# A change to a kernel

A Trainium2 kernel in raw Bass. Each change is traced through the code before it is run; then its result is given, and at the end why.

## The inputs

From the reference program:

~~~python
D_MODEL = 1024
BATCH = 1
SEQ = 512
DEPTH = 1
PLE_DIM = 256
EPS = 1e-6
GLA_HEADS = 4
GLA_DK = D_MODEL // 2 // GLA_HEADS
GLA_DV = D_MODEL // GLA_HEADS
GLA_RANK = 16
GLA_TAU = 16.0
GLA_CHUNK = 64
GLA_QK_W = GLA_HEADS * GLA_DK
GLA_V_W = GLA_HEADS * GLA_DV
ATT_GROUPS = ((128, 1), (512, 4), (2048, 16))
ATT_HEADS_PER_GROUP = 4
ATT_HEAD_DIM = 128
N_ATT_GROUPS = len(ATT_GROUPS)
N_ATT_HEADS = N_ATT_GROUPS * ATT_HEADS_PER_GROUP
ATT_W = ATT_HEADS_PER_GROUP * ATT_HEAD_DIM
ATT_BLOCK = 128
REL_BUCKETS = 32
REL_MAX_DIST = 2048
D_FF = 4 * D_MODEL
NEG_INF = -1e30
SPLIT_SIZES = (GLA_QK_W, GLA_QK_W, GLA_V_W, GLA_V_W, GLA_RANK,
               N_ATT_GROUPS * 3 * ATT_W, 2 * D_MODEL)
IN_COLS = sum(SPLIT_SIZES)
DEPTH_2 = 2
CHUNK = 64
A_HEADS = 4
A_WIDTH = D_MODEL
A_HEAD_DIM = A_WIDTH // A_HEADS
CONV_WIDTH = 4
B_HEADS = 8
B_WIDTH = D_MODEL
B_HEAD_DIM = B_WIDTH // B_HEADS
SB_BLOCK = 128
POOL_WINDOWS = (2, 4, 8, 16)
C_GROUPS = len(POOL_WINDOWS)
def setup_inputs(seed=0):
    out = dict(first_inputs(seed))
    for name, value in second_inputs(seed + 1).items():
        if name != "x":
            out[name + "_2"] = value
    return out
def setup_inputs(seed=0):
    import zlib
    import numpy as np
    out = dict(_drawn_inputs(seed))
    spreads = {}
    factors = {'ln1': 2.82,
     'b_a': 2.754,
     'gla_gn': 5.937,
     'ln3': 200.0,
     'post_norm_g_2': 2.889,
     'bias_i_2': 64.0,
     'head_norm_g_2': 4.201,
     'ln2': 7.067,
     'p': 3.075,
     'w_pp': 3.098,
     'w_pg': 4.45}
    for name, (base, spread) in spreads.items():
        noise = np.random.default_rng([zlib.crc32(name.encode()), seed]).standard_normal(out[name].shape)
        drawn = base * np.exp(spread * noise) if base else spread * noise
        out[name] = __import__('jax').numpy.asarray(drawn.astype(out[name].dtype))
    for name, factor in factors.items():
        out[name] = (out[name] * factor).astype(out[name].dtype)
    return out
~~~

## The kernel

This version passes the check below. Parts that the changes do not touch are left out, as marked.

~~~python
from contextlib import ExitStack
import numpy as np
import concourse.bass as bass
from concourse import mybir
F32 = mybir.dt.float32
F32R = mybir.dt.float32r
U32 = mybir.dt.uint32
ACT = mybir.ActivationFunctionType
ALU = mybir.AluOpType
AX = mybir.AxisListType.X
P = 128
SEQ = 512
MT = SEQ // P
D = 1024
KD = D // P
NCOL = 512
# ... lines 17 to 23 left out
REL_BUCKETS, REL_MAX_DIST = 32, 2048
D_FF, PLE = 4 * D, 256
LSTM_HEADS, LSTM_HD, CONV = 4, 256, 4
LO_AT = 32
SB_HEADS = 8
POOL_WINDOWS = (2, 4, 8, 16)
# ... lines 30 to 33 left out
KEYS = (2 * P, P, P)
# ... lines 35 to 37 left out
    half = REL_BUCKETS // 2
# ... lines 39 to 59 left out
def plan_slabs(W):
    slabs = []
    def slab(name, w, col, row=0, rows=D, banks=MT):
# ... lines 63 to 109 left out
    for at, name in enumerate(("lstm_k", "lstm_v")):
# ... lines 111 to 113 left out
    for at, name in enumerate(("lstm_o", "lstm_z")):
        for i in range(2):
            slab(name, w_ab, (3 + at) * D + i * NCOL)
    for half in range(2):
        for at, name in enumerate(("sb_q", "sb_k", "sb_v")):
# ... lines 119 to 128 left out
    def pool_mix(g):
# ... lines 130 to 139 left out
    first = bank0 = used0 = 0
    filled = [0] * 4
    for at, s in enumerate(slabs):
        s.at, s.first, s.bank0, s.used0, s.end = at, first, bank0, used0, bank0 + s.banks
# ... lines 144 to 152 left out
def two_blocks(nc, W, out):
    slabs = plan_slabs(W)
    by_name = {}
# ... lines 156 to 160 left out
    with ctx:
        def sb(name, shape, dt=F32):
            return ctx.enter_context(nc.sbuf_tensor(name, shape, dt))
        def sem(name):
            return ctx.enter_context(nc.semaphore(name))
# ... lines 166 to 185 left out
        cols = sb("cols", [P, 140])
# ... lines 187 to 189 left out
        rstd = sb("rstd", [P, 16])
        scale = sb("scale", [P, MT])
# ... lines 192 to 198 left out
        lstm_den = sb("lstm_den", [P, 16])
        lstm_m = sb("lstm_m", [LSTM_HEADS, MT + 1])
# ... lines 201 to 205 left out
        def view(at, *shape):
            n = int(np.prod(shape))
            assert at + n <= ARENA, (at, shape)
            v = arena[:, at:at + n]
            names = "abc"[:len(shape)]
            if len(shape) == 1:
                return v
            return v.rearrange(f"p ({' '.join(names)}) -> p {' '.join(names)}", **{c: k for c, k in zip(names, shape)})
# ... lines 214 to 229 left out
        ln1_row, ln2_row, pre1_row = view(8192, D), view(20480, D), view(4096, D)
# ... lines 231 to 248 left out
        lstm_q, lstm_k = view(0, KD, SEQ), view(4096, KD, SEQ)
        conv_raw = view(8192, 4, SEQ)
        lstm_v, k_wa = view(8192, MT, LSTM_HEADS * (LSTM_HD + 1)), view(12304, MT, D)
        lstm_c = view(16400, 2 * LSTM_HEADS, LSTM_HD + 1)
# ... lines 253 to 262 stand in the diff
        sb_q, sb_k = [view(8192, 4, SEQ), view(4096, 4, SEQ)], [view(10240, 4, SEQ), view(6144, 4, SEQ)]
        sb_v, sb_o = [view(12288, MT, SEQ), view(14336, MT, SEQ)], view(0, MT, D)
        sb_l, sb_at = view(16384, 2, SEQ), view(17408, 2, SEQ)
        sb_gate = view(12288, MT, SEQ)
        y, y_gain = view(8192, MT, D), view(0, MT, D)
        post_row = [view(16384, D), view(17408, D)]
        odd_z = view(0, 16, SEQ)
# ... lines 270 to 272 left out
        LN3, GN, HN, BA, PS, CONV_AT = 0, 8, 16, 24, 28, 44
# ... lines 274 to 278 left out
        proj_full, proj_free = sem("proj_full"), sem("proj_free")
# ... lines 280 to 293 left out
        x_final, x_half = sem("x_final"), sem("x_half")
# ... lines 295 to 310 left out
        lstm_if_copied, lstm_f_moved = sem("lstm_if_copied"), sem("lstm_f_moved")
        lstm_f_ready, lstm_l1 = sem("lstm_f_ready"), sem("lstm_l1")
# ... lines 313 to 319 stand in the diff
        lstm_gated, ya_ready = sem("lstm_gated"), sem("ya_ready")
# ... lines 321 to 323 left out
        pre1_loaded = sem("pre1_loaded")
# ... lines 325 to 339 left out
        ALL = slice(0, MT)
        def tile(m):
            return slice(m, m + 1)
# ... lines 343 to 371 left out
        LOOP_SLABS = slabs[first_up.at:first_up.at + 6]
# ... lines 373 to 444 left out
            def step(ins):
                steps[0] += 1
                ins.then_inc(pool_step, 1)
                pool.wait_ge(pool_step, steps[0])
# ... lines 449 to 479 left out
        def _(act):
            steps = [0]
            def step(ins):
                steps[0] += 1
                ins.then_inc(act_step, 1)
                act.wait_ge(act_step, steps[0])
# ... lines 486 to 491 left out
            def prepare(end_):
                while prepared[0] < end_:
                    w_hi_of(prepared[0])
                    prepared[0] += 1
            def ahead(s):
                until = s
                while until.at + 1 < len(slabs) and (until is s or until.n == 0):
                    until = slabs[until.at + 1]
                prepare(s.first + s.n)
                prepare(min(until.first + until.n, s.first + s.n + RING - 2))
            def bank(s, c):
                act.wait_ge(proj_full, s.bank0 + c + 1)
                return proj[:, s.phys(c), :]
# ... lines 505 to 531 left out
            def sum_squares(src, m, half, what=0, scratch=None):
                col = (what * 2 + half) * MT + m
                return act.activation(squares[:, col if scratch is None else scratch, :], src[:, m, half * NCOL:(half + 1) * NCOL], ACT.Square,
                                      accum_out=stat[:, col:col + 1])
# ... lines 536 to 560 left out
            def own_root(src, s, m):
                act.wait_ge(proj_free, s.bank0 + m + 1)
                step(sum_squares(src, m, 1))
                root_of_rest(m, MT + m, 2 * MT + m).then_inc(root_ready, 1)
            def next_root(m):
                act.wait_ge(x_half, m + 1)
                step(sum_squares(x, m, 0, 1, scratch=m))
                step(mean_part(slice(2 * MT + m, 2 * MT + m + 1), slice(3 * MT + m, 3 * MT + m + 1)))
                act.wait_ge(x_final, MT + m + 1)
                step(sum_squares(x, m, 1, 1, scratch=MT + m))
                root_of_rest(MT + m, 3 * MT + m, 3 * MT + m).then_inc(root2_ready, 1)
            def token_hi(name, m, s=None):
                if s is not None:
                    act.wait_ge(proj_full, s.bank0 + m + 1)
                for b in range(2):
                    act.wait_ge(turned, TURN_AT[name] + 2 * m + b + 1)
                    act.copy(act_hi[:, 4 * b:4 * b + 4, m * P:(m + 1) * P],
                             work[:, 2 * (m % 2) + b, :].rearrange("p (k t) -> p k t", t=P)).then_inc(act_hi_ready, 1)
# ... lines 579 to 695 left out
            for h in range(ATT_HEADS):
# ... lines 697 to 699 left out
                act.copy(att_pt[0][:, 0:512], work[:, 0, :]).then_inc(pt_copied[0], 1)
                act.copy(att_pt[0][:, 512:7 * P], work[:, 1, 0:3 * P]).then_inc(pt_copied[0], 1)
            act.preload_act_table_set("sigmoid_and_others")
            for i, s in enumerate(by_name["mix_gate"]):
                ahead(s)
                for c in range(4):
                    act.activation(mix[:, 4 * i + c, :], bank(s, c), ACT.Sigmoid).then_inc(proj_free, 1)
# ... lines 707 to 711 left out
            ahead(by_name["att_out"][1])
            fill_hi("act", ACT_AT["mix"], KD, src=mix, ready=(mix_ready, lambda k: k + 1), k0=4)
            mixes = by_name["mix_out"]
            ahead(mixes[0])
            act.wait_ge(aux_ready, AUX_AT["att"] + 4)
# ... lines 717 to 729 stand in the diff
            def mlp_turned(full, n, par, n0):
                for c in range(4):
# ... lines 732 to 738 left out
            ups, downs = by_name["mlp_up"], by_name["mlp_down"]
# ... lines 740 to 742 left out
            s0 = LOOP_SLABS[0]
# ... lines 744 to 776 left out
            first, second = by_name["ple_gate"]
            prepare(by_name["ple_p"][1].first + by_name["ple_p"][1].n)
            half_squared(x, 1, (proj_free, downs[-1].bank0)).then_inc(sums_ready, 1)
# ... lines 780 to 782 left out
            for i, s in enumerate(by_name["ple_p"]):
                for m in range(MT):
                    act.copy(ple_pp[:, m, i * NCOL:(i + 1) * NCOL], bank(s, m)).then_inc(proj_free, 1)
                if i == 0:
                    fill_hi("act", ACT_AT["ln3"], KD, turn=TURN_AT["ln3"], gain=LN3, k0=4)
                    prepare(first.first + 6)
            def embedding_gate(s, m, n):
# ... lines 790 to 798 stand in the diff
            act.wait_ge(gate_scale_ready, 1)
# ... lines 800 to 829 stand in the diff
            prepare(by_name["lstm_q"][1].first + KD)
            act.wait_ge(lstm_f_ready, 1)
# ... lines 832 to 838 stand in the diff
            act.activation(row["emt"], row["emt"], ACT.Exp, scale=-1.0).then_inc(lstm_exps, 1)
# ... lines 840 to 854 stand in the diff
            v4 = lstm_v.rearrange("p m (h c) -> p m h c", h=LSTM_HEADS)
            for h in range(LSTM_HEADS):
                if h + 1 < LSTM_HEADS:
                    for s, j in heads_beside[h + 2]:
                        prepare(s.first + j + 1)
# ... lines 860 to 866 left out
                for s, j in heads_beside[h + 1]:
                    if j == s.n - 1:
                        i = by_name["lstm_v"].index(s)
                        for m in range(MT):
                            act.activation(v4[:, m, 2 * i:2 * i + 2, 0:LSTM_HD],
                                           bank(s, m).rearrange("p (h c) -> p h c", h=2), ACT.Copy,
                                           scale=even_r[:, m:m + 1]).then_inc(proj_free, 1)
# ... lines 874 to 947 left out
            for r in range(2):
                act.dma_start(post_row[r], bass.AP(W["post_norm_g_2"].tensor, r * D, [[0, P], [1, D]]))\
                   .then_inc(post_loaded, 16)
            act.dma_start(pre1_row, bass.AP(W["pre_norm_g_2"].tensor, D, [[0, P], [1, D]])).then_inc(pre1_loaded, 16)
# ... lines 952 to 965 stand in the diff
                ahead(s)
                for c in range(4):
                    act.activation(odd_z[:, 4 * i + c, :], bank(s, c), ACT.Silu).then_inc(proj_free, 1)
            def pool_hi_of(n):
                act.wait_ge(pool_done, n + 1)
                act.copy(aux(n % 8)[0], pooled[:, n % 4, :]).then_inc(aux_hi_ready, 1)
            for g, s in enumerate(by_name["pool_in"]):
                ahead(s)
                for c in range(4):
                    if g:
                        act.wait_ge(pool_done, 4 * (g - 1) + c + 1)
                    act.copy(pool_raw[:, c, POOL_PAD:PADDED], bank(s, c)).then_inc(proj_free, 1)
                if g + 1 == len(POOL_WINDOWS):
                    fill_hi("act", ACT_AT["mixa"], KD, src=odd_z, after=end("pool_in"),
# ... lines 980 to 990 stand in the diff
            ahead(by_name["odd_out0"][1])
            halves_squared(y, by_name["odd_out1"])
            for m in range(MT):
                own_root(y, by_name["odd_out1"][1], m)
        @block.vector
        def _(vec):
            steps = [0]
            def step(ins):
                steps[0] += 1
                ins.then_inc(vec_step, 1)
                vec.wait_ge(vec_step, steps[0])
            def bank(s, c):
                vec.wait_ge(proj_full, s.bank0 + c + 1)
                return proj[:, s.phys(c), :]
            def fill_lo(pair, base, n, turn=False, gain=None, src=None, k0=0):
                hi_sem, sem_ = (act_hi_ready, act_ready) if pair == "act" else (aux_hi_ready, aux_ready)
                for k in range(k0, n):
# ... lines 1008 to 1010 left out
                    if gain is None:
                        vec.tensor_tensor(lo, v, hi.bitcast(F32), ALU.subtract).then_inc(sem_, 1)
# ... lines 1013 to 1021 left out
            def token_scale(name, which=ALL):
                vec.wait_ge(root_ready, ROOT_AT[name] + which.start + 1)
                return vec.reciprocal(rstd[:, which], root[:, which])
            def second_scale(name, which=ALL):
                vec.wait_ge(root2_ready, SUMS2_AT[name] + which.start + 1)
                second = slice(MT + which.start, MT + which.stop)
                step(vec.reciprocal(rstd[:, second], root[:, second]))
            def add_to_x(s, i, m):
                xm = x[:, m, i * NCOL:(i + 1) * NCOL]
                vec.tensor_tensor(xm, xm, bank(s, m), ALU.add).then_inc(proj_free, 1)
            def normed(name, m, src, by, gains):
                for half in range(2):
                    h_ = slice(half * NCOL, (half + 1) * NCOL)
                    vec.scalar_tensor_tensor(normed_x[name][:, m, h_], src[:, m, h_], by, gains[:, h_], ALU.mult, ALU.mult)\
                       .then_inc(x_normed, 1)
            def token_lo(name, m):
                for b in range(2):
                    k, t = slice(4 * b, 4 * b + 4), slice(m * P, (m + 1) * P)
                    vec.wait_ge(act_hi_ready, ACT_AT[name] + 2 * m + b + 1)
                    vec.tensor_tensor(act_lo[:, k, t], work[:, 2 * (m % 2) + b, :].rearrange("p (k t) -> p k t", t=P),
                                      act_hi[:, k, t].bitcast(F32), ALU.subtract).then_inc(act_ready, 1)
# ... lines 1043 to 1203 left out
            def through_gate(s, first):
                for c in range(4):
                    t = mix[:, first + c, :]
                    vec.tensor_tensor(t, t, bank(s, c), ALU.mult).then_inc(proj_free, 1)
            def mixed(s, first):
                for c in range(4):
                    t, u = mix[:, first + c, :], mix[:, KD + first + c, :]
                    vec.wait_ge(proj_free, s.bank0 + c + 1)
                    vec.tensor_tensor(t, t, u, ALU.add).then_inc(mix_ready, 1)
# ... lines 1213 to 1218 left out
            through_gate(att1, KD + 4)
            mixed(att1, 4)
            fill_lo("act", ACT_AT["mix"], KD, src=mix, k0=4)
            mixes = by_name["mix_out"]
# ... lines 1223 to 1235 stand in the diff
                    vec.wait_ge(proj_free, full + (c + 1))
                    if n0 + c >= 2:
# ... lines 1238 to 1242 left out
                    vec.tensor_tensor(lo, relu_sq[:, c % 2, :], hi.bitcast(F32), ALU.subtract).then_inc(aux_ready, 1)
            def mlp_add(full, i):
                for m in range(MT):
                    xm = x[:, m, i * NCOL:(i + 1) * NCOL]
                    vec.wait_ge(proj_full, full + (m + 1))
                    vec.tensor_tensor(xm, xm, proj[:, m, :], ALU.add).then_inc(proj_free, 1)
# ... lines 1249 to 1267 left out
            token_scale("ln3").then_inc(gate_scale_ready, 1)
            fill_lo("act", ACT_AT["ln3"], KD, turn=True, gain=LN3, k0=4)
            def embedded(i, m):
                s, n = by_name["ple_gate"][i], i * MT + m
                part = slice(i * NCOL, (i + 1) * NCOL)
                vec.wait_ge(proj_free, s.bank0 + m + 1)
                g_, xm = ple_sig[:, n % 4, :], x[:, m, part]
                step(vec.tensor_tensor(g_, g_, ple_pp[:, m, part], ALU.mult))
                vec.tensor_tensor(xm, xm, g_, ALU.add).then_inc(ple_done, 1)
                vec.wait_ge(ple_done, n + 1)
                vec.tensor_tensor(normed_x["pre0"][:, m, part], xm, even_row[:, part], ALU.mult).then_inc(x_normed, 1)
            def final_gain(i, m):
                part = slice(i * NCOL, (i + 1) * NCOL)
# ... lines 1281 to 1295 stand in the diff
            vec.scalar_tensor_tensor(scale[:], stat[:, ALL], EPS, scale[:], ALU.mult, ALU.add).then_inc(scale_ready, 1)
            vec.wait_ge(root2_ready, 1)
# ... lines 1298 to 1302 left out
            for m in range(MT):
                vec.tensor_scalar(x[:, m, :], ple_pp[:, m, :], rstd[:, m:m + 1], None, ALU.mult).then_inc(x_final, 1)
            vec.wait_ge(r_row_full, 1)
            step(vec.tensor_copy(even_r_row, work[:, 0, :]))
            H = LSTM_HEADS
            def raw_rows(n):
                s = (by_name["lstm_q"] + by_name["lstm_k"])[n]
                for c in range(4):
                    if n:
                        vec.wait_ge(conv_done, 4 * (n - 1) + c + 1)
                    vec.tensor_tensor(conv_raw[:, c, :], bank(s, c), even_r_row, ALU.mult).then_inc(proj_free, 1)
            def convolve(n, c):
                at, i = n // 2, n % 2
                s = (by_name["lstm_q"] + by_name["lstm_k"])[n]
                u, o_ = conv_raw[:, c, :], (lstm_q, lstm_k)[at][:, 4 * i + c, :]
# ... lines 1318 to 1324 stand in the diff
                    if back < CONV - 1:
                        step(ins)
# ... lines 1327 to 1345 stand in the diff
            step(vec.tensor_tensor(row["a"], row["i"], row["b"], ALU.subtract))
            for c in range(MT):
                t0, t1 = c * P, (c + 1) * P
                step(vec.tensor_tensor_scan(row["e"][:, t0:t1], row["a"][:, t0:t1], row["a"][:, t0:t1],
                                            lstm_m[:, c:c + 1], ALU.max, ALU.max))
# ... lines 1351 to 1371 stand in the diff
            vec.tensor_tensor(parts["inter"][LO_AT:LO_END, :], row["inter"], parts["inter"][0:H, :].bitcast(F32), ALU.subtract)\
               .then_inc(parts_ready, 1)
            raw_rows(2)
# ... lines 1375 to 1377 left out
            vec.tensor_copy(decay[:, 0:MT * H], work[:, 1, 0:MT * H]).then_inc(lstm_cols_ready, 1)
# ... lines 1379 to 1385 left out
            vec.wait_ge(conv_done, 16)
            step(vec.memset(va[:, :, :, LSTM_HD:LSTM_HD + 1], 1.0))
            for h in range(H):
                vec.wait_ge(neg_e_full, h + 1)
                vec.tensor_tensor(lstm_w[:, h % 2, :].rearrange("p (m t) -> p m t", m=MT),
                                  work[:, 1, :].rearrange("p (m t) -> p m t", m=MT),
                                  upto_neg[:].unsqueeze(1).to_broadcast([P, MT, P]), ALU.add).then_inc(w_masked, 1)
# ... lines 1393 to 1435 left out
            for i, s in enumerate(by_name["lstm_o"]):
                for m in range(MT):
                    vec.wait_ge(proj_free, s.bank0 + m + 1)
                    h_ = lstm_h[:, m, i * NCOL:(i + 1) * NCOL]
# ... lines 1440 to 1443 left out
            for i, s in enumerate(by_name["lstm_z"]):
                for m in range(MT):
                    vec.wait_ge(proj_free, s.bank0 + m + 1)
                    for hh in range(2):
                        h = 2 * i + hh
                        h_ = lstm_h[:, m, h * LSTM_HD:(h + 1) * LSTM_HD]
# ... lines 1450 to 1477 left out
            def gated(i):
                vec.wait_ge(sb_o_copied, SB_UNITS // 2 * (i + 1))
                for m in range(MT):
                    vec.wait_ge(proj_free, by_name["sb_z"][i].bank0 + m + 1)
                    o_ = sb_o[:, m, i * NCOL:(i + 1) * NCOL]
                    vec.tensor_tensor(o_, o_, sb_gate[:, m, :], ALU.mult).then_inc(yb_ready, 1)
            def first_half_out(name, i):
                s = by_name[name][i]
                for m in range(MT):
                    vec.tensor_copy(y[:, m, i * NCOL:(i + 1) * NCOL], bank(s, m)).then_inc(proj_free, 1)
# ... lines 1488 to 1490 left out
            for i in range(SB_STEPS + 1):
# ... lines 1492 to 1495 left out
                for s, j in beside[i]:
# ... lines 1497 to 1504 left out
                    elif s is by_name["even_out0"][0]:
                        first_half_out("even_out0", 0)
            gated(1)
            first_half_out("even_out0", 1)
            def layer_out(name, first, second):
# ... lines 1510 to 1544 stand in the diff
            def pool_lo_of(n):
                vec.wait_ge(aux_hi_ready, AUX_AT["pool"] + n + 1)
                hi, lo = aux(n % 8)
                vec.tensor_tensor(lo, pooled[:, n % 4, :], hi.bitcast(F32), ALU.subtract).then_inc(aux_ready, 1)
# ... lines 1549 to 1554 left out
            for g, s in enumerate(by_name["pool_in"]):
# ... lines 1556 to 1558 left out
                for c in range(4):
                    if g and c == 3 - g:
                        pool_mixed(g - 1)
                    vec.wait_ge(proj_free, s.bank0 + c + 1)
# ... lines 1563 to 1579 left out
        def _(pe):
# ... lines 1581 to 1613 left out
            def slab_by_banks(s, pair, groups, before=None, tokens_ready=None):
# ... lines 1615 to 1634 left out
            ONE_BY_ONE, TWO_BY_TWO, LAST_TWO = ((0,), (1,), (2,), (3,)), ((0, 1), (2, 3)), ((0,), (1,), (2, 3))
            def features_by_half(s, name, before):
# ... lines 1637 to 1655 left out
            def turn_tokens(name, m):
                for b in range(2):
                    pe.wait_ge(x_normed, normed_count(name, m, b))
                    if m >= 2:
                        pe.wait_ge(act_ready, ACT_AT[name] + 2 * (m - 2) + b + 1)
                    for k in range(4 * b, 4 * b + 4):
                        ins = pe.transpose(work[:, 2 * (m % 2) + b, (k % 4) * P:(k % 4 + 1) * P],
                                           normed_x[name][:, m, k * P:(k + 1) * P], ident[:])
                    ins.then_inc(turned, 1)
            def slabs_of(name, kind, pair="act", ready=None, skip=0):
                ss = by_name[name][skip:]
                s0 = ss[0]
# ... lines 1668 to 1693 left out
            def ahead_of(tile):
                def before(k):
# ... lines 1696 to 1700 left out
            def early_tiles(name, at):
                def before(c, j):
                    if (c, j) in at:
                        turn_tokens(name, at.index((c, j)))
                return before
            def late_tiles(name, at):
                def before(half, j):
                    if half == 0 and j in at:
                        turn_tokens(name, MT - len(at) + at.index(j))
                return before
# ... lines 1711 to 1784 left out
            for g in range(3):
# ... lines 1786 to 1793 left out
                for h in range(ATT_HEADS):
# ... lines 1795 to 1797 left out
                    for z in range(4):
                        q_ = att_q[:, h, natural(z)]
                        if g == 0:
                            k0 = max(z - 1, 0) * P
                            n_ = P if z == 0 else 2 * P
                            o_ = work[:, 2 * (h % 2) + z // 2, (z % 2) * 2 * P:(z % 2) * 2 * P + n_]
# ... lines 1804 to 1825 left out
            def probs_turned(u):
                h, g = u // 3, u % 3
                pe.wait_ge(p_scaled, u + 1)
                if g == 0:
                    if h:
                        pe.wait_ge(pt_copied[2], h)
                    for at, (z, kb) in enumerate(pairs):
                        k0 = z * KEYS[0] + (0 if kb < z else P)
# ... lines 1834 to 1868 left out
            slab(by_name["att_out"][0], "features", pair="aux0", ready=(aux_ready, AUX_AT["att"]), before=two_tiles)
            slabs_of("gla_out", "features", ready=ready_act("gla"))
# ... lines 1871 to 1882 stand in the diff
                for at, s in enumerate(LOOP_SLABS):
                    t = at // 3
# ... lines 1885 to 1903 left out
            slab(downs[last + 1], "tokens", pair="aux1", before=after_two)
            ple0, ple1 = by_name["ple_p"]
            slab(ple0, "tokens", pair="aux0", ready=(aux_ready, AUX_AT["p"]))
# ... lines 1907 to 1922 stand in the diff
            k0, k1 = by_name["lstm_k"]
            slab(k0, "features")
            pe.wait_ge(lstm_exps, 4)
            pe.wait_ge(act_ready, ACT_AT["pre0"] + KD)
# ... lines 1927 to 1940 left out
            pe.wait_ge(parts_ready, 2)
            for h in range(H):
                pe.wait_ge(conv_silu, 8 + 2 * h + 2)
# ... lines 1944 to 2027 left out
            for i in range(SB_STEPS + 1):
# ... lines 2029 to 2036 left out
                    weights_turned(i - 1)
                if 2 <= i < SB_STEPS:
# ... lines 2039 to 2046 stand in the diff
                slab(mixes[g], "features", pair=f"aux{g % 2}", ready=(aux_ready, AUX_AT["pool"] + 4 * g))
            slab(ins_[0], "features")
            for g in range(1, len(POOL_WINDOWS)):
# ... lines 2050 to 2080 left out
~~~

## The check

Each version is built for the chip and then run in the instruction-level simulator with its race detector on. The run must end, and the outputs must be finite and agree with the reference within bounds. A version can fail by a data race, a semaphore race, a deadlock, NaN or inf, wrong values, a read of memory that it has not written, or a refusal by the build. The simulator fills memory that was never written with NaN and refuses most reads of bytes that still belong to an earlier tile.

## Change 1, to the kernel above

~~~diff
--- before.py
+++ after.py
@@ -253,10 +253,11 @@
         lstm_s, lstm_w = view(18456, 4, SEQ), view(20504, 2, SEQ)
         row = {k: view(16400 + i * SEQ, SEQ)[0:LSTM_HEADS, :] for i, k in enumerate(
             ("i", "f", "min", "l1", "b", "a", "e", "wa", "emt"))}
-        row["neg_e"], row["inter"] = row["l1"], row["min"]
+        row["inter"] = row["min"]
         LO_END = LO_AT + LSTM_HEADS
         parts = {name: nc.alloc_sbuf_tensor_at(f"parts_{name}", [LO_END, SEQ], F32R, offset=arena_at + 4 * at)
                  for name, at in (("neg_e", 21528), ("inter", 22040))}
+        parts_made = view(21528, 2 * SEQ)[0:LO_END, :]
         if_rows = view(16400 + 8 * SEQ, SEQ)[0:2 * LSTM_HEADS, :]
         lstm_reset = view(21008, SEQ)
         lstm_h, gate_tmp = view(4096, MT, D), view(17408, 2, SEQ)
@@ -313,7 +314,7 @@
         lstm_rows, lstm_exps = sem("lstm_rows"), sem("lstm_exps")
         inter_hi, parts_ready = sem("inter_hi"), sem("parts_ready")
         lstm_cols_full, lstm_cols_ready = sem("lstm_cols_full"), sem("lstm_cols_ready")
-        conv_done, conv_silu = sem("conv_done"), sem("conv_silu")
+        conv_tap, conv_done, conv_silu = sem("conv_tap"), sem("conv_done"), sem("conv_silu")
         qk_full, neg_e_full, inter_full, lstm_kt_full = sem("qk_full"), sem("neg_e_full"), sem("inter_full"), sem("lstm_kt_full")
         w_masked, w_ready, s_ready, q_inter = sem("w_masked"), sem("w_ready"), sem("s_ready"), sem("q_inter")
         lstm_kt_ready, lstm_upd_full, lstm_c_ready = sem("lstm_kt_ready"), sem("lstm_upd_full"), sem("lstm_c_ready")
@@ -717,13 +718,17 @@
             act.dma_start(ln2_row, bass.AP(W["ln2"].tensor, 0, [[0, P], [1, D]])).then_inc(ln2_row_loaded, 16)
             halves_squared(x, mixes)
             s, up0 = mixes[1], by_name["mlp_up"][0]
-            for m in range(MT):
-                own_root(x, s, m)
-                prepare(up0.first + (0, 0, 2, 8)[m])
-                if m:
-                    token_hi("ln2", m - 1, s)
-                prepare(up0.first + (0, 0, 6, 8)[m])
-            token_hi("ln2", MT - 1, s)
+            own_root(x, s, 0)
+            token_hi("ln2", 0, s)
+            own_root(x, s, 1)
+            prepare(up0.first + 4)
+            token_hi("ln2", 1, s)
+            prepare(up0.first + 7)
+            own_root(x, s, 2)
+            own_root(x, s, 3)
+            prepare(up0.first + KD)
+            token_hi("ln2", 2, s)
+            token_hi("ln2", 3, s)
             act.dma_start(ple_in, W["p"][0, 0].rearrange("(m p) c -> p m c", p=P)).then_inc(ple_loaded, 16)
             act.dma_start(ln_f_row, bass.AP(W["ln_f"].tensor, 0, [[0, P], [1, D]])).then_inc(ple_loaded, 16)
             act.dma_start(even_row, bass.AP(W["pre_norm_g_2"].tensor, 0, [[0, P], [1, D]])).then_inc(ple_loaded, 16)
@@ -790,9 +795,10 @@
                 if n >= 4:
                     act.wait_ge(ple_done, n - 3)
                 act.activation(ple_sig[:, n % 4, :], bank(s, m), ACT.Sigmoid, scale=rstd[:, m:m + 1]).then_inc(proj_free, 1)
-            def both_squared(m, half):
+            def x_squared(m, half):
                 act.wait_ge(ple_done, half * MT + m + 1)
-                sum_squares(x, m, half)
+                return sum_squares(x, m, half)
+            def gain_squared(m, half):
                 act.wait_ge(x_gain_ready, half * MT + m + 1)
                 return sum_squares(ple_pp, m, half, what=1)
             ahead(first)
@@ -800,30 +806,42 @@
             for m in range(MT):
                 embedding_gate(first, m, m)
             prepare(second.first + second.n)
-            both_squared(0, 0)
-            both_squared(1, 0)
+            x_squared(0, 0)
+            x_squared(1, 0)
             embedding_gate(second, 0, MT)
-            both_squared(2, 0)
-            both_squared(3, 0)
+            x_squared(2, 0)
+            x_squared(3, 0)
+            token_hi("pre0", 0, second)
             embedding_gate(second, 1, MT + 1)
-            token_hi("pre0", 0, second)
             q0 = by_name["lstm_q"][0]
+            prepare(q0.first + 3)
+            token_hi("pre0", 1, second)
+            prepare(q0.first + 7)
             embedding_gate(second, 2, MT + 2)
-            prepare(q0.first + 2)
-            token_hi("pre0", 1, second)
-            prepare(q0.first + 5)
             embedding_gate(second, 3, MT + 3)
             prepare(q0.first + KD)
             sqrt_table()
             token_hi("pre0", 2, second)
             token_hi("pre0", 3, second)
             for m in range(MT):
-                ins = both_squared(m, 1)
+                x_squared(m, 1)
+            for half in range(2):
+                for m in range(MT):
+                    ins = gain_squared(m, half)
             ins.then_inc(sums_ready, 1)
             act.wait_ge(scale_ready, 1)
             second_root(scale[:], 0, MT, eps=eps_sq_col)
             token_root("ln_f")
-            prepare(by_name["lstm_q"][1].first + 4)
+            conv_slabs = by_name["lstm_q"] + by_name["lstm_k"]
+            def first_tap(n):
+                for c in range(4):
+                    at, i = n // 2, n % 2
+                    act.wait_ge(proj_free, conv_slabs[n].bank0 + c + 1)
+                    tap = CONV_AT + (CONV - 1) * 16 + 8 * at + 4 * i + c
+                    act.activation((lstm_q, lstm_k)[at][:, 4 * i + c, :], conv_raw[:, c, :], ACT.Copy,
+                                   scale=cols[:, tap:tap + 1]).then_inc(conv_tap, 1)
+            prepare(by_name["lstm_q"][1].first + 6)
+            first_tap(0)
             act.preload_act_table_set("natural_log_exp_and_others")
             act.wait_ge(lstm_if_copied, 1)
             act.dma_start(row["f"], if_rows[LSTM_HEADS:]).then_inc(lstm_f_moved, 16)
@@ -832,7 +850,18 @@
             step(act.activation(row["l1"], row["f"], ACT.Abs))
             step(act.activation(row["l1"], row["l1"], ACT.Exp, scale=-1.0))
             act.activation(row["l1"], row["l1"], ACT.Ln, bias=1.0).then_inc(lstm_l1, 1)
-            prepare(by_name["lstm_k"][0].first + 3)
+            def convolved(n):
+                for c in range(4):
+                    act.wait_ge(conv_done, 4 * n + c + 1)
+                    t = (lstm_q, lstm_k)[n // 2][:, 4 * (n % 2) + c, :]
+                    act.activation(t, t, ACT.Silu).then_inc(conv_silu, 1)
+            k0, k1 = by_name["lstm_k"]
+            prepare(k0.first + 3)
+            convolved(0)
+            prepare(k0.first + 7)
+            first_tap(1)
+            prepare(k0.first + KD)
+            act.preload_act_table_set("natural_log_exp_and_others")
             act.wait_ge(lstm_rows, 1)
             act.activation(row["inter"], row["inter"], ACT.Exp).then_inc(lstm_exps, 1)
             act.activation(row["wa"], row["wa"], ACT.Exp).then_inc(lstm_exps, 1)
@@ -840,15 +869,13 @@
             act.activation(lstm_dec[:], lstm_dec[:], ACT.Exp).then_inc(lstm_exps, 1)
             act.wait_ge(lstm_exps, 4)
             act.copy(parts["inter"][0:LSTM_HEADS, :], row["inter"]).then_inc(inter_hi, 1)
-            conv_slabs = by_name["lstm_q"] + by_name["lstm_k"]
-            def convolved(n):
-                for c in range(4):
-                    act.wait_ge(conv_done, 4 * n + c + 1)
-                    t = (lstm_q, lstm_k)[n // 2][:, 4 * (n % 2) + c, :]
-                    act.activation(t, t, ACT.Silu).then_inc(conv_silu, 1)
-            for n, s in enumerate(conv_slabs[1:]):
-                convolved(n)
-                ahead(s)
+            prepare(k1.first + 4)
+            convolved(1)
+            prepare(k1.first + KD)
+            first_tap(2)
+            convolved(2)
+            ahead(k1)
+            first_tap(3)
             for s, j in heads_beside[0] + heads_beside[1]:
                 prepare(s.first + j + 1)
             convolved(3)
@@ -952,14 +979,22 @@
             fill_hi("act", ACT_AT["yb"], KD, turn=TURN_AT["yb"], after=end("sb_z"), beside=by_name["even_out1"][0])
             halves_squared(y, by_name["even_out1"])
             s, z0 = by_name["even_out1"][1], by_name["odd_z"][0]
-            for m in range(MT):
-                own_root(y, s, m)
-                prepare(z0.first + (0, 0, 2, 7)[m])
-                if m:
-                    token_hi("pre1", m - 1, s)
-                next_root(m)
-                prepare(z0.first + (0, 0, 5, 8)[m])
-            token_hi("pre1", MT - 1, s)
+            own_root(y, s, 0)
+            next_root(0)
+            token_hi("pre1", 0, s)
+            own_root(y, s, 1)
+            prepare(z0.first + 2)
+            next_root(1)
+            prepare(z0.first + 5)
+            token_hi("pre1", 1, s)
+            prepare(z0.first + 7)
+            own_root(y, s, 2)
+            own_root(y, s, 3)
+            prepare(z0.first + KD)
+            next_root(2)
+            next_root(3)
+            token_hi("pre1", 2, s)
+            token_hi("pre1", 3, s)
             prepare(z0.first + KD)
             act.preload_act_table_set("silu_and_others")
             for i, s in enumerate(by_name["odd_z"]):
@@ -980,11 +1015,18 @@
                             ready=(proj_free, lambda k: by_name["pool_mix"][k // 4].bank0 + k % 4 + 1))
                 if g:
                     ahead(by_name["pool_mix"][g - 1])
+                out0, mix3 = by_name["odd_out0"][0], by_name["pool_mix"][3]
+                if g + 1 == len(POOL_WINDOWS):
+                    prepare(out0.first + 4)
                 for c in range(4):
                     pool_hi_of(4 * g + c)
-                    if c == 1 and g + 1 < len(POOL_WINDOWS):
+                    if g + 1 == len(POOL_WINDOWS):
+                        prepare((out0.first + KD, mix3.first + 2, mix3.first + 4, mix3.first + 4)[c])
+                    elif c == 1:
                         prepare(by_name["pool_in"][g + 1].first + KD)
             ahead(by_name["odd_out0"][0])
+            for m in range(MT):
+                act.copy(y[:, m, 0:NCOL], bank(by_name["odd_out0"][0], m)).then_inc(proj_free, 1)
             ahead(by_name["pool_mix"][3])
             fill_hi("aux", AUX_AT["mixb"], KD, src=odd_z[:, KD:2 * KD, :], after=end("pool_mix"),
                     ready=(proj_free, lambda k: by_name["pool_mix"][2 + k // 4].bank0 + k % 4 + 1))
@@ -1223,13 +1265,21 @@
             for m in range(MT):
                 add_to_x(mixes[0], 0, m)
             vec.wait_ge(ln2_row_loaded, 16)
-            for m in range(MT):
-                add_to_x(mixes[1], 1, m)
-                if m:
-                    token_lo("ln2", m - 1)
+            def normed_ln2(m):
                 step(token_scale("ln2", tile(m)))
                 normed("ln2", m, x, rstd[:, m:m + 1], ln2_row)
-            token_lo("ln2", MT - 1)
+            add_to_x(mixes[1], 1, 0)
+            normed_ln2(0)
+            add_to_x(mixes[1], 1, 1)
+            token_lo("ln2", 0)
+            normed_ln2(1)
+            token_lo("ln2", 1)
+            add_to_x(mixes[1], 1, 2)
+            add_to_x(mixes[1], 1, 3)
+            normed_ln2(2)
+            normed_ln2(3)
+            token_lo("ln2", 2)
+            token_lo("ln2", 3)
             ups, downs = by_name["mlp_up"], by_name["mlp_down"]
             def mlp_rest(full, n, par, n0):
                 for c in range(4):
@@ -1281,15 +1331,19 @@
                 vec.tensor_tensor(ple_pp[:, m, part], x[:, m, part], ln_f_row[:, part], ALU.mult).then_inc(x_gain_ready, 1)
             for m in range(MT):
                 embedded(0, m)
-                final_gain(0, m)
-            for m in range(MT):
-                embedded(1, m)
-                if m:
-                    token_lo("pre0", m - 1)
-                if m == MT - 1:
+            for pair in ((0, 1), (2, 3)):
+                for m in pair:
+                    embedded(1, m)
+                for m in pair:
                     token_lo("pre0", m)
-                final_gain(1, m)
+            for i in range(2):
+                for m in range(MT):
+                    final_gain(i, m)
             vec.memset(ones, 1.0)
+            step(vec.memset(lstm_reset, 1.0))
+            step(vec.memset(lstm_reset.rearrange("p (m t) -> p m t", m=MT)[:, :, 0:1], 0.0))
+            step(vec.memset(lstm_m[:, 0:1], 0.0))
+            step(vec.memset(parts_made, 0.0))
             token_sums("ln_f")
             step(vec.tensor_tensor(scale[:], stat[:, 2 * MT:3 * MT], stat[:, 3 * MT:4 * MT], ALU.add))
             vec.wait_ge(sums_added, SUMS_AT["ln_f"] + 1)
@@ -1318,7 +1372,7 @@
                 vec.wait_ge(proj_free, s.bank0 + c + 1)
                 tap = [cols[:, CONV_AT + k * 16 + 8 * at + 4 * i + c:CONV_AT + k * 16 + 8 * at + 4 * i + c + 1]
                        for k in range(CONV)]
-                step(vec.tensor_scalar(o_, u, tap[CONV - 1], None, ALU.mult))
+                vec.wait_ge(conv_tap, 4 * n + c + 1)
                 for back in range(1, CONV):
                     ins = vec.scalar_tensor_tensor(o_[:, back:], u[:, 0:SEQ - back], tap[CONV - 1 - back], o_[:, back:],
                                                    ALU.mult, ALU.add)
@@ -1327,19 +1381,17 @@
                 ins.then_inc(conv_done, 1)
             raw_rows(0)
             convolve(0, 0)
+            convolve(0, 1)
             s = by_name["lstm_if"][0]
             wait_used(vec, (s, s.n - 1))
             step(vec.tensor_tensor(if_rows, work[0:2 * H, 1, :], even_r_row[0:2 * H, :], ALU.mult))
             vec.tensor_scalar(row["i"], if_rows[0:H], lstm_b[:, 0:1], None, ALU.add).then_inc(lstm_if_copied, 1)
-            convolve(0, 1)
+            convolve(0, 2)
             vec.wait_ge(lstm_f_moved, 16)
             vec.tensor_scalar(row["f"], row["f"], lstm_b[:, 1:2], None, ALU.add).then_inc(lstm_f_ready, 1)
-            convolve(0, 2)
+            convolve(0, 3)
             vec.wait_ge(lstm_f_ready, 1)
             step(vec.tensor_scalar(row["min"], row["f"], 0.0, None, ALU.min))
-            step(vec.memset(lstm_reset, 1.0))
-            step(vec.memset(lstm_reset.rearrange("p (m t) -> p m t", m=MT)[:, :, 0:1], 0.0))
-            step(vec.memset(lstm_m[:, 0:1], 0.0))
             vec.wait_ge(lstm_l1, 1)
             step(vec.tensor_tensor(row["min"], row["min"], row["l1"], ALU.subtract))
             step(vec.tensor_tensor_scan(row["b"], lstm_reset[0:H, :], row["min"], 0.0, ALU.mult, ALU.add))
@@ -1351,21 +1403,15 @@
                 step(vec.tensor_tensor(lstm_m[:, c + 1:c + 2], row["b"][:, t1 - 1:t1], row["e"][:, t1 - 1:t1], ALU.add))
             def chunks(r):
                 return row[r].rearrange("p (m t) -> p m t", m=MT)
+            raw_rows(1)
             e_last = chunks("e")[:, :, P - 1:P]
-            step(vec.memset(lstm_den[:, 0:1], 0.0))
-            zeros = lstm_den[0:LO_END, 0:1].to_broadcast([LO_END, SEQ])
-            step(vec.tensor_copy(parts["neg_e"][:], zeros))
-            step(vec.tensor_copy(parts["inter"][:], zeros))
-            step(vec.tensor_scalar(row["neg_e"], row["e"], -1.0, None, ALU.mult))
-            step(vec.tensor_copy(parts["neg_e"][0:H, :], row["neg_e"]))
-            vec.tensor_tensor(parts["neg_e"][LO_AT:LO_END, :], row["neg_e"], parts["neg_e"][0:H, :].bitcast(F32), ALU.subtract)\
-               .then_inc(parts_ready, 1)
+            step(vec.tensor_scalar(parts["neg_e"][0:H, :], row["e"], -1.0, None, ALU.mult))
+            vec.scalar_tensor_tensor(parts["neg_e"][LO_AT:LO_END, :], row["e"], -1.0, parts["neg_e"][0:H, :].bitcast(F32),
+                                     ALU.mult, ALU.subtract).then_inc(parts_ready, 1)
             vec.tensor_tensor(chunks("inter"), lstm_m[:, 0:MT].unsqueeze(2).to_broadcast([H, MT, P]), chunks("e"), ALU.subtract)
             vec.tensor_tensor(chunks("wa"), chunks("a"), e_last.to_broadcast([H, MT, P]), ALU.subtract)
             vec.tensor_tensor(row["emt"], row["b"], row["e"], ALU.add)
             vec.tensor_tensor(lstm_dec[:], lstm_m[:, 0:MT], e_last[:, :, 0], ALU.subtract).then_inc(lstm_rows, 1)
-            convolve(0, 3)
-            raw_rows(1)
             for c in range(4):
                 convolve(1, c)
             vec.wait_ge(inter_hi, 1)
@@ -1510,35 +1556,52 @@
                 if name == "post0":
                     fill_lo("act", ACT_AT["yb"], KD, turn=True)
                 else:
-                    first_half_out("odd_out0", 0)
                     pool_mixed(3)
                     fill_lo("aux", AUX_AT["mixb"], KD, src=odd_z[:, KD:2 * KD, :])
                     first_half_out("odd_out0", 1)
                 vec.wait_ge(proj_free, end(first))
                 vec.wait_ge(post_loaded, 32)
-                for i, s in enumerate(by_name[second]):
+                s0, s1 = by_name[second]
+                def summed(s, i, m):
                     part = slice(i * NCOL, (i + 1) * NCOL)
+                    vec.tensor_tensor(y[:, m, part], y[:, m, part], bank(s, m), ALU.add).then_inc(proj_free, 1)
+                    vec.wait_ge(proj_free, s.bank0 + m + 1)
+                    step(vec.tensor_tensor(y_gain[:, m, part], y[:, m, part],
+                                           post_row[0 if name == "post0" else 1][:, part], ALU.mult))
+                def into_x(m):
+                    step(token_scale(name, tile(m)))
+                    for half, done in ((0, x_half), (1, x_final)):
+                        h_ = slice(half * NCOL, (half + 1) * NCOL)
+                        vec.scalar_tensor_tensor(x[:, m, h_], y_gain[:, m, h_], rstd[:, m:m + 1], x[:, m, h_], ALU.mult, ALU.add)\
+                           .then_inc(done, 1)
+                def next_normed(m):
+                    second_scale("pre1", tile(m))
+                    normed("pre1", m, x, rstd[:, MT + m:MT + m + 1], pre1_row)
+                for m in range(MT):
+                    summed(s0, 0, m)
+                if name == "post1":
                     for m in range(MT):
-                        vec.tensor_tensor(y[:, m, part], y[:, m, part], bank(s, m), ALU.add).then_inc(proj_free, 1)
-                        vec.wait_ge(proj_free, s.bank0 + m + 1)
-                        step(vec.tensor_tensor(y_gain[:, m, part], y[:, m, part],
-                                               post_row[0 if name == "post0" else 1][:, part], ALU.mult))
-                        if i == 0:
-                            continue
-                        step(token_scale(name, tile(m)))
-                        for half, done in ((0, x_half), (1, x_final)):
-                            h_ = slice(half * NCOL, (half + 1) * NCOL)
-                            vec.scalar_tensor_tensor(x[:, m, h_], y_gain[:, m, h_], rstd[:, m:m + 1], x[:, m, h_], ALU.mult, ALU.add)\
-                               .then_inc(done, 1)
-                        if name == "post0":
-                            if m:
-                                token_lo("pre1", m - 1)
-                            else:
-                                vec.wait_ge(pre1_loaded, 16)
-                            second_scale("pre1", tile(m))
-                            normed("pre1", m, x, rstd[:, MT + m:MT + m + 1], pre1_row)
+                        summed(s1, 1, m)
+                        into_x(m)
+                    return
+                summed(s1, 1, 0)
+                into_x(0)
+                vec.wait_ge(pre1_loaded, 16)
+                next_normed(0)
+                summed(s1, 1, 1)
+                token_lo("pre1", 0)
+                into_x(1)
+                next_normed(1)
+                token_lo("pre1", 1)
+                for m in (2, 3):
+                    summed(s1, 1, m)
+                for m in (2, 3):
+                    into_x(m)
+                for m in (2, 3):
+                    next_normed(m)
+                for m in (2, 3):
+                    token_lo("pre1", m)
             layer_out("post0", "even_out0", "even_out1")
-            token_lo("pre1", MT - 1)
             step(vec.memset(pool_raw[:, :, 0:POOL_PAD], 0.0))
             step(vec.memset(pool_sum[:, :, 0:POOL_PAD], 0.0))
             n = 0
@@ -1871,12 +1934,12 @@
             slab(by_name["att_out"][1], "features", pair="aux0")
             s = by_name["mix_out"][0]
             slab(s, "tokens", ready=ready_act("mix"))
-            slab_by_banks(by_name["mix_out"][1], "act", ONE_BY_ONE, before=early_tiles("ln2", [(2, 1), (3, 1), (3, 7)]))
+            slab_by_banks(by_name["mix_out"][1], "act", LAST_TWO, before=early_tiles("ln2", [(1, 7), (2, 4)]))
             ups, downs = by_name["mlp_up"], by_name["mlp_down"]
             def down_pair(g):
                 for i in range(2):
                     slab(downs[2 * g + i], "tokens", pair=f"aux{g % 2}", ready=(aux_ready, AUX_AT["mlp"] + 4 * g))
-            features_by_half(ups[0], "ln2", late_tiles("ln2", [4]))
+            features_by_half(ups[0], "ln2", late_tiles("ln2", [4, 6]))
             slab(ups[1], "features")
             down_pair(0)
             with pe.Fori(0, LOOP_TURNS) as i:
@@ -1907,16 +1970,16 @@
             turned_x(downs[-1], range(4, KD))
             slab(ple1, "tokens", pair="aux0")
             slab(by_name["ple_gate"][0], "tokens", ready=ready_act("ln3"))
-            slab_by_banks(by_name["ple_gate"][1], "act", ONE_BY_ONE, before=early_tiles("pre0", [(2, 3), (3, 1), (3, 6)]))
-            def last_tile(half, j):
-                if (half, j) == (0, 3):
-                    turn_tokens("pre0", MT - 1)
+            slab_by_banks(by_name["ple_gate"][1], "act", LAST_TWO, before=early_tiles("pre0", [(1, 7), (2, 5)]))
+            def last_tiles(half, j):
+                if half == 0 and j in (3, 6):
+                    turn_tokens("pre0", 2 + (3, 6).index(j))
                 elif (half, j) == (1, 6):
                     pe.wait_ge(r_diag_ready, 1)
                     for m in range(MT):
                         ins = pe.matmul(work[:, 0, natural(m)], ones, even_diag[:, natural(m)], start=True, stop=True)
                     ins.then_inc(r_row_full, 1)
-            features_by_half(by_name["lstm_q"][0], "pre0", last_tile)
+            features_by_half(by_name["lstm_q"][0], "pre0", last_tiles)
             narrow_slab(by_name["lstm_if"][0], work[:, 1, :])
             slab(by_name["lstm_q"][1], "features")
             H = LSTM_HEADS
@@ -2039,8 +2102,8 @@
                     values(i - 2)
             pe.wait_ge(yb_ready, 2 * MT)
             slab(by_name["even_out1"][0], "tokens", ready=ready_act("yb"), before=turn(sb_o, act_ready, ACT_AT["yb"]))
-            slab_by_banks(by_name["even_out1"][1], "act", ONE_BY_ONE, before=early_tiles("pre1", [(2, 3), (3, 1)]))
-            features_by_half(by_name["odd_z"][0], "pre1", late_tiles("pre1", [1, 6]))
+            slab_by_banks(by_name["even_out1"][1], "act", LAST_TWO, before=early_tiles("pre1", [(2, 2), (2, 6)]))
+            features_by_half(by_name["odd_z"][0], "pre1", late_tiles("pre1", [6, 7]))
             slabs_of("odd_z", "features", skip=1)
             ins_, mixes = by_name["pool_in"], by_name["pool_mix"]
             def mix_group(g):
~~~

### Trace

1. Hunks in order.
 - Views: drops `row["neg_e"]`, adds `parts_made` = arena words 21528..22552, partitions 0..35.
 - New semaphore `conv_tap`.
 - ACT ln2: `own_root`, `token_hi` and `prepare` reordered.
 - ACT ple: `both_squared` split into `x_squared` and `gain_squared`; pre0 tiles reordered.
 - ACT lstm: `first_tap(n)` writes the first convolution tap; `convolved` and `prepare` moved.
 - ACT pre1 reordered. ACT pool: earlier `prepare` calls; ACT copies `odd_out0[0]` into `y`.
 - Vector: ln2, pre0, post0/pre1 pairing; four memsets moved up; tap multiply dropped; `raw_rows(1)` earlier; `neg_e` built in two operations.
 - PE: `LAST_TWO` replaces `ONE_BY_ONE`; turn positions changed.

2. ln2 turns. `early_tiles("ln2", [(1, 7), (2, 4)])` gives tiles 0 and 1; `late_tiles("ln2", [4, 6])` gives `MT - 2 + index`, tiles 2 and 3. Does the chain close? Tile 0: vector adds bank 0, ACT `own_root(x, s, 0)`, vector `normed_ln2(0)`, PE turns at (1,7), ACT `token_hi("ln2", 0, s)`. Vector `add_to_x(mixes[1], 1, 1)` precedes `token_lo("ln2", 0)`, so `own_root(x, s, 1)` is served. Tile 1 turns at (2,4) after `normed_ln2(1)`. The waits close without a cycle.

3. Tiles 2 and 3 reuse `work` slots 0..3 and wait for `act_ready` of tiles 0 and 1; `token_lo` for both comes before `add_to_x(mixes[1], 1, 2)`. ACT prepares `up0.first + 7` before `own_root(x, s, 2)`, so PE reaches j=6 with six tiles consumed. Overwriting `act_hi` columns is guarded by `act.wait_ge(proj_full, s.bank0 + m + 1)`. Closed.

4. pre0. ACT runs gate(second,0), then `token_hi("pre0", 0)`. PE at (1,7) needs `embedded(1,0)`, which needs only that gate. Vector then wants `embedded(1,1)`, served by gate(second,1), after which tile 1 turns at (2,5). `token_lo` 0 and 1 precede `embedded(1,2)`. `ple_sig` slot n%4 is rewritten under `act.wait_ge(ple_done, n - 3)`: n=6 waits for 3, so entry 2 is finished. Tiles 2 and 3 turn at (0,3) and (0,6); ACT prepares `q0.first + KD` before `token_hi` of both. Closed.

5. Sums. `final_gain` is now called after all `embedded` calls, still in (i, m) order, so `half * MT + m + 1` keeps its meaning. `gain_squared(3, 1)` is last and carries `sums_ready`. `ple_pp` is overwritten by `final_gain` only after `embedded` has read it, in an operation that `step` waits for. Closed.

6. Moved memsets. `lstm_reset` is 21008..21520 and `parts_made` 21528..22552; `if_rows` ends at 21008, so the lstm views do not collide, and `lstm_w` ends at 21528. Is anything from the ple phase still live there? `ln2_row` (20480..21504) is finished. The homes of `ln_f_row`, `even_row`, `squares` and `ones` are left out. ACT may still write `squares` then. No printed line shows an overlap; a residual risk remains.

7. `parts`. `parts_made` has the same base as `neg_e` and spans both tensors: 21528 + 1024 = 22552 = 22040 + 512. Rows 4..31 are therefore zeroed before PE reads. Is the two-step value right? hi = round(-e), lo = (e * -1) - hi, as before. Both SBUF inputs start at partition 0, so the quadrant warning in the Trainium skill's VectorE page does not apply. The `lstm_den` memset only fed `zeros` in printed code.

8. `first_tap`. Tap column `CONV_AT + (CONV - 1) * 16 + 8 * at + 4 * i + c` equals the old `tap[CONV - 1]`. It waits for `proj_free` of that bank, incremented by `raw_rows(n)` on completion, so `conv_raw` is written. The vector waits for `conv_tap >= 4n+c+1` before reading `o_[:, back:]`. Column 0 comes from ACT alone, and Silu waits for `conv_done`, which follows `conv_tap`. `raw_rows(1)` overwrites `conv_raw[c]` only after `conv_done`, hence after the tap read. No race.

9. Deadlock around lstm. ACT: `first_tap(0)` needs `raw_rows(0)`, which needs `r_row_full`, whose root work is already done on ACT. Vector: convolve(0,0), (0,1), `lstm_if_copied`; ACT moves f; convolve(0,2), `lstm_f_ready`; convolve(0,3); ACT l1. `convolved(0)` needs `conv_done` 4, issued before the `lstm_l1` wait. `first_tap(1)` needs `raw_rows(1)`, now before `parts` and after the scans, which need only `lstm_l1`. The vector then reaches `lstm_rows`, and convolve(1,c) needs `conv_tap` 5..8, already served. ACT `inter_hi` depends only on `lstm_rows`. `first_tap(2)` waits for `raw_rows(2)`, which follows `inter_hi`; `convolved(1)` precedes it with `conv_done` 8. The order closes.

10. Ring progress there: `prepare(k0.first + KD)` needs PE to eat q1, whose banks were freed by `raw_rows(0)`; `prepare(k1.first + KD)` needs k0, freed by `raw_rows(1)`, before `first_tap(2)`. PE reaches `lstm_exps` 4 after k0, already sent by ACT. Closed.

11. post0/pre1. Vector: summed(0), into_x(0), next_normed(0), summed(1), token_lo(0). ACT: own_root(0), next_root(0), token_hi(0), own_root(1). PE turns tile 0 at (2,2), whose banks 2 and 3 were released by `summed(s0, 0, m)`. Tile 1 turns at (2,6) after next_root(1); tiles 2 and 3 at j=6, 7 of `odd_z`. `prepare(z0.first + 2)` comes before `next_root(1)`, and six tiles of the last group can already be consumed by then. x is read by `normed` after `root2_ready`, which follows `x_final`. Closed.

12. `odd_out0[0]` copied by ACT. Could vector increments for `pool_mix[3]` meet PE waits meant for `odd_out0`? The fulls of `pool_mix[3]` depend on PE reusing the four proj banks ACT frees; the `slab` body is left out, but ACT-to-vector hand-overs of this kind (`pool_in` to `pool_mix`) already exist. The vector reads `y` after `vec.wait_ge(proj_free, end(first))`. Views of `pooled` and `pool_raw` against y (8192..12288) are left out.

13. Pool prepares: `mix3.first + 2` stands before `pool_hi_of(14)`. With a short ring, PE would have to consume part of `odd_out0[0]`, needing the vector's mixa low half. RING and that vector line are left out; a cycle is possible but not shown.

14. Forecast: every printed chain closes. The riskiest new access is ACT's write of the first tap against the vector's accumulation, closed by `vec.wait_ge(conv_tap, 4 * n + c + 1)`. Remaining doubts, ranked: a ring cycle in step 13, then an overlap in step 6 or 12. A pass is the likelier result.

Verdict before the run: it passes the check (chance of passing: 69 in 100).

### Result

The version read memory that it had not written, or went out of bounds.

~~~text
RuntimeError: Attempt to read data for sbuf tensor parts_neg_e_53 (id: 45) accessed memory that's potentially conflicting with
  - arena (line 163, 
~~~

## Trying a fix

The message, cut after `arena (line 163,`, says that a read of `parts_neg_e_53` (id 45) meets bytes held under another tensor, `arena`; line 163 belongs to `arena`. `parts["neg_e"]` is a separate tensor laid over `arena` at word 21528. The change drops the two copies of zeros through `parts` and adds `step(vec.memset(parts_made, 0.0))`, where `parts_made` is a view of `arena`. Afterwards only rows 0..3 and 32..35 are written through `parts["neg_e"]`, so rows 4..31 still belong to `arena` when all 36 rows are read, likely by the PE matmul in left-out lines. `parts["inter"]` at 22040 has the same slip. A repair can write the zeros through both tensors. The early place keeps the intended move, and the earlier copy form keeps the F32R output dtype that passed before.

~~~diff
--- before.py
+++ after.py
@@ -258,5 +258,4 @@
         parts = {name: nc.alloc_sbuf_tensor_at(f"parts_{name}", [LO_END, SEQ], F32R, offset=arena_at + 4 * at)
                  for name, at in (("neg_e", 21528), ("inter", 22040))}
-        parts_made = view(21528, 2 * SEQ)[0:LO_END, :]
         if_rows = view(16400 + 8 * SEQ, SEQ)[0:2 * LSTM_HEADS, :]
         lstm_reset = view(21008, SEQ)
@@ -1344,5 +1343,8 @@
             step(vec.memset(lstm_reset.rearrange("p (m t) -> p m t", m=MT)[:, :, 0:1], 0.0))
             step(vec.memset(lstm_m[:, 0:1], 0.0))
-            step(vec.memset(parts_made, 0.0))
+            step(vec.memset(lstm_den[:, 0:1], 0.0))
+            zeros = lstm_den[0:LO_END, 0:1].to_broadcast([LO_END, SEQ])
+            step(vec.tensor_copy(parts["neg_e"][:], zeros))
+            step(vec.tensor_copy(parts["inter"][:], zeros))
             token_sums("ln_f")
             step(vec.tensor_tensor(scale[:], stat[:, 2 * MT:3 * MT], stat[:, 3 * MT:4 * MT], ALU.add))
~~~

Both tensors then own all 36 rows before any partial write, and each copy waits for its own step, so the later reads see zeros in rows 4..31. The copies cover the same bytes at the same place as the failed memset. The risk is that a left-out view of the embedding phase still uses words 21528..22552, or that a fault later than this read, such as the ring order in the pool phase, was hidden. A pass is still likelier. Chance of passing: 76 in 100.

The patched version passed the check.

The run confirms that zeros written under the tensors' own names end the refusal, with the early place kept. It does not show that the old program computed wrongly: the same words receive the same zeros, so the patch quiets the check (the patched version was not run on a chip). It gives up the single memset and brings back the `lstm_den` one. The place before `parts["neg_e"][0:H, :]` is written, where the version before the change has the copies, should also serve; it was not tried with the rest of this change. The two copies were not tested apart. The read of rows 4..31 stands in left-out lines: the message names the tensor, but the printed part of it does not give the rows or the reading instruction.

## Why change 1 failed

The rule that decides comes from the stated check: most reads of bytes that still belong to another tile are refused, and equal addresses do not change whose they are. Before the change, `step(vec.tensor_copy(parts["neg_e"][:], zeros))` and its twin for `inter` wrote each tensor whole under its own name. By the code's addresses a chip would find the zeros in place, ordered by `step` and `parts_ready`.

The trace in hindsight. Step 7 went wrong: "Rows 4..31 are therefore zeroed before PE reads." Its arithmetic is right, but it took equal addresses to make the write count for the other tensor and never asked under which name the bytes were written. The printed code shows both names: `parts` comes from `nc.alloc_sbuf_tensor_at`, `parts_made` from `view`.

Step 14 named the first-tap write as the riskiest access, while the new memset was the one. The doubts of steps 12 and 13 concern lines that the patched version keeps. So does most of step 6's: the patched version still writes the same words at the same early place, and it passed the simulator.

Two smaller slips did not decide the run. Step 1 counts "four memsets moved up", but three moved; the memset of `parts_made` is new and stands in for the two removed copies. Step 6 says that "the lstm views do not collide", but by address `lstm_w` (20504..21528) covers `lstm_reset` (21008..21520); this is harmless because the printed vector write of `lstm_w` comes after the scan that reads `lstm_reset`.

To carry over. When a change moves the initialisation of a tensor placed over another one to a view of the underlying tensor, check that all bytes later read under the overlaid name are also written under that name; matching addresses do not satisfy this simulator.
